# A change to a kernel

A Trainium2 kernel in raw Bass. Each change is traced through the code before it is run; then its result is given, and at the end why.

## The inputs

From the reference program:

~~~python
D_MODEL = 1024
BATCH = 1
SEQ = 512
DEPTH = 1
HEAD_DIM = 64
FOX_HEADS = 8
SB_HEADS = 4
POOL_GROUPS = 4
POOL_WINDOWS = (2, 4, 8, 16)
POOL_GROUP_DIM = 64
FOX_W = FOX_HEADS * HEAD_DIM
SB_W = SB_HEADS * HEAD_DIM
POOL_W = POOL_GROUPS * POOL_GROUP_DIM
D_MIX = FOX_W + POOL_W + SB_W
Q_BLOCK = 128
EPS = 1e-6
NEG = -1e30
IN_SPLITS = (
    FOX_W, FOX_W, FOX_W, FOX_W,
    FOX_HEADS,
    POOL_W, POOL_W,
    SB_W, SB_W, SB_W, SB_W,
)
D_IN = sum(IN_SPLITS)
PLE_DIM = 256
MIX_WIDTH = D_MODEL
ATTN_WIDTH = MIX_WIDTH // 2
CONV_WIDTH = MIX_WIDTH - ATTN_WIDTH
V_DIM = 64
NOPE_DIM = 64
ROPE_DIM = 32
N_ATTN_HEADS = ATTN_WIDTH // V_DIM
Q_RANK = D_MODEL // 4
KV_RANK = D_MODEL // 4
N_CONV_GROUPS = 8
CONV_K = 3
IN_COLS = Q_RANK + KV_RANK + ROPE_DIM + 3 * CONV_WIDTH
D_FF = ((8 * D_MODEL // 3 + 255) // 256) * 256
ROPE_THETA = 10000.0
_drawn_inputs = setup_inputs
def setup_inputs(seed=0):
    out = dict(first_inputs(seed))
    for name, value in second_inputs(seed + 1).items():
        if name != "x":
            out[name + "_2"] = value
    return out
def setup_inputs(seed=0):
    import zlib
    import numpy as np
    out = dict(_drawn_inputs(seed))
    spreads = {}
    factors = {'norm_g': 3.305,
     'q_norm_g': 31.107,
     'k_norm_g': 28.742,
     'pool_scale': 21.964,
     'ple_norm_2': 121.162,
     'mix_pre_norm_2': 8.0,
     'q_norm_2': 8.0,
     'kv_norm_2': 8.0,
     'attn_group_norm_2': 64.0,
     'conv_group_norm_2': 64.0,
     'mix_post_norm_2': 61.913,
     'ffn_pre_norm_2': 45.378,
     'ffn_post_norm_2': 63.124}
    for name, (base, spread) in spreads.items():
        noise = np.random.default_rng([zlib.crc32(name.encode()), seed]).standard_normal(out[name].shape)
        drawn = base * np.exp(spread * noise) if base else spread * noise
        out[name] = __import__('jax').numpy.asarray(drawn.astype(out[name].dtype))
    for name, factor in factors.items():
        out[name] = (out[name] * factor).astype(out[name].dtype)
    return out
~~~

## The kernel

This version passes the check below. Parts that the changes do not touch are left out, as marked.

~~~python
from contextlib import ExitStack
import numpy as np
import concourse.bass as bass
from concourse import mybir
P = 128
F32 = mybir.dt.float32
F32R = mybir.dt.float32r
BF16 = mybir.dt.bfloat16
I32 = mybir.dt.int32
ALU = mybir.AluOpType
ACT = mybir.ActivationFunctionType
AX_X = mybir.AxisListType.X
LOG_EXP = "natural_log_exp_and_others"
S, D = 512, 1024
T = S // P
KD = D // P
HD = 64
FOX_H, SB_H, MLA_H = 8, 4, 8
# ... lines 19 to 21 left out
SF_W = SB_H * HD + FOX_H
LQ_W = RANK + ROPE
UQ_W = MLA_H * QK2
FF = 2816
NF = FF // P
EPS = 1e-6
NEG = -1e30
# ... lines 29 to 35 stand in the diff
SB_ORDER = (0, 1, 3, 2)
SIDE = (5, 7)
OUT2_ORDER = ((0, 0), (0, 1), (1, 0), (2, 0), (3, 0), (1, 1), (2, 1), (3, 1))
CHUNKS = (("fq", 4), ("fv", 4), ("fk", 4), ("sf", 3), ("pg", 2), ("px", 2), ("fg", 4), ("sg", 2), ("sq", 2),
          ("sk", 2), ("out1", 8), ("lq", 3), ("lkv", 2), ("conv", 12), ("uq", 2), ("uk", 1), ("uv", 1),
          ("out2c", 4), ("out2a", 4), ("ple", 2), ("ffn", 2 * NF), ("down", NF), ("pgate", 8))
CH, NCH = {}, 0
for _name, _n in CHUNKS:
    CH[_name] = NCH
# ... lines 45 to 56 left out
def psum_tiles():
    tiles = {}
    for k in range(KD):
        tiles["h1", k] = (4 + k % 4, "dve", None)
    def group(name, banks, drainer, width_chunks, n=T):
        for t in range(n):
            chunk = CH[width_chunks[0]] + width_chunks[1] if t == n - 1 else None
            tiles[name, t] = (banks[t % len(banks)], drainer, chunk)
    group("fq", (0, 1, 2, 3), "act", ("fq", 3))
    group("fv", (4, 5, 6, 7), "act", ("fv", 3))
    for i in range(FOX_H // 2):
        tiles["qT", i] = (4 + i, "act", None)
    group("fk", (0, 1, 2, 3), "act", ("fk", 3))
    tiles["R1", 0] = (7, "dve", None)
    group("sf", (4, 5, 6, 7), "act", ("sf", 2))
    n = 0
    for name in ("pg", "kT", "lfT", "px", "fg", "y", "sg"):
        for i in range({"kT": FOX_H // 2, "lfT": 1, "fg": 4}.get(name, 2)):
            tiles[name, i] = (SIDE[1 - i] if name == "sg" else n % 8, "act" if name == "kT" else "dve",
                              None if name in ("lfT", "y", "kT") else CH[name] + i)
            n += 1
    for name in ("sq", "sk"):
        for i in range(2):
# ... lines 80 to 98 stand in the diff
    group("lkv", (4, 5, 6, 7), "act", ("lkv", 1))
    tiles["R2", 0] = (3, "dve", None)
    n = 0
    for j in range(4):
        for i, name in enumerate(("c", "xv", "b")):
            tiles[name, j] = (n % 8, "dve", CH["conv"] + 3 * j + i)
            n += 1
        for i in range(4 if j == 1 else 0):
            tiles["latT", i] = (n % 8, "act" if i else "dve", None)
# ... lines 108 to 117 left out
    group("uv", (5, 6, 0, 3), "act", ("uv", 0))
# ... lines 119 to 153 left out
def tile_counts(tiles):
    full, drained, before, out = 0, {"act": 0, "dve": 0, "dve_last": 0}, {}, {}
    for key, (bank, drainer, chunk) in tiles.items():
# ... lines 157 to 159 left out
        own = (drainer, drained[drainer])
        out[key] = (bank, ("tile", full) if chunk is None else ("chunk", chunk + 1), before.get(bank), own)
        before[bank] = own
    return out
def hybrid_kernel(nc, x_d, w_d, cols_d, pos_d, wpool_d, pt_d, gains_d, out_d):
    tiles = tile_counts(psum_tiles())
    with ExitStack() as ctx:
        def sb(name, shape, dt=F32):
            return ctx.enter_context(nc.sbuf_tensor(name, shape, dt))
        def sem(name):
            return ctx.enter_context(nc.semaphore(name))
        x = sb("x", [P, T, D])
        h = sb("h", [P, 2, D])
        aT_hi = sb("aT_hi", [P, KD, S], F32R)
        aT_lo = sb("aT_lo", [P, KD, S], F32R)
        raw = sb("raw", [P, RAW, CW])
        w_hi = sb("w_hi", [P, SLOTS, CW], F32R)
        w_lo = sb("w_lo", [P, SLOTS, CW], F32R)
        g_post = sb("g_post", [P, D])
        g_col = sb("g_col", [P, KD])
        g_col2 = sb("g_col2", [P, KD])
        g_col3 = sb("g_col3", [P, KD])
        R = sb("R", [P, S])
# ... lines 183 to 189 stand in the diff
        mask_lt = sb("mask_lt", [P, P], BF16)
        neg_tri = sb("neg_tri", [P, P])
        neg_one = sb("neg_one", [P, P])
        ones = sb("ones", [P, 1])
        cols = sb("cols", [P, NCOL])
        wpool = sb("wpool", [P, 2, P])
        pos_i = sb("pos_i", [P, T], I32)
        pos_f = sb("pos_f", [P, T])
        cs = sb("cs", [P, 2, T, HALF])
        stat = sb("stat", [P, 4, 64])
        negmax = sb("negmax", [P, 8])
        esum = sb("esum", [P, 8])
        erec = sb("erec", [P, 8])
        bank = [ctx.enter_context(nc.psum_tensor(f"bank{i}", [P, 512], F32)) for i in range(8)]
# ... lines 204 to 206 left out
        def view(base, at, *shape):
            v = base[:, at:at + int(np.prod(shape))]
            if len(shape) == 2:
                v = v.rearrange("p (a b) -> p a b", b=shape[1])
# ... lines 211 to 231 left out
        sp = [PT[:, 0, :, :], ar(11296, T, S)]
        az = [PT[:, 1, :, :], ar(13344, T, S)]
        ea = [ar(15392, T, S), ar(17440, T, S)]
# ... lines 235 to 253 left out
        g_col_in, g_col2_in = sem("g_col_in"), sem("g_col2_in")
# ... lines 255 to 265 left out
        hi_made, hi_shared, w_split, w_used = sem("hi_made"), sem("hi_shared"), sem("w_split"), sem("w_used")
        tile_full = sem("tile_full")
# ... lines 268 to 273 left out
        sk_read = sem("sk_read")
        lf_abs, lf_exp, lf_made, cum_made = sem("lf_abs"), sem("lf_exp"), sem("lf_made"), sem("cum_made")
        pooled_made = sem("pooled_made")
        sines = sem("sines")
        angles = sem("angles")
# ... lines 279 to 285 stand in the diff
        lat_scaled, roped, conv_c, conv_y, sq_y = (sem("lat_scaled"), sem("roped"), sem("conv_c"), sem("conv_y"),
                                                   sem("sq_y"))
        sqs_made = sem("sqs_made")
        group_rsqrt, y2_made = sem("group_rsqrt"), sem("y2_made")
        ffn_scaled, ffn_gate, ffn_act = sem("ffn_scaled"), sem("ffn_gate"), sem("ffn_act")
# ... lines 291 to 293 left out
        def full(eng, key):
            kind, n = tiles[key][1]
            eng.wait_ge(tile_full if kind == "tile" else w_used, n)
        def tbank(key):
            return bank[tiles[key][0]]
# ... lines 299 to 301 left out
        def z_tile(i, kb):
            start = 0 if kb == 3 else kb * P
            return bank[3 * (i % 2) + (0, 1, 2, 1)[kb]][:, start:start + S - kb * P]
# ... lines 305 to 331 left out
        def _(pool):
# ... lines 333 to 336 left out
            def masks():
# ... lines 338 to 340 left out
                nc.gpsimd.memset(neg_tri[:, :], -1.0).then_inc(masks_made, 1)
                nc.gpsimd.memset(neg_one[:, :], -1.0).then_inc(masks_made, 1)
# ... lines 343 to 353 left out
            def split_halves(c, s):
                for half in range(2):
                    pool.wait_ge(raw_in[s] if half else w_first_in, 16)
                    at = slice(half * 512, (half + 1) * 512)
                    hi = nc.gpsimd.tensor_scalar(w_hi[:, s, at], raw[:, s, at], 1.0, 1.0, ALU.mult, ALU.mult)
                    hi.then_inc(hi_made if half else w_half, 1)
                    pool.wait_ge(hi_made if half else w_half, 1)
                    lo = nc.gpsimd.tensor_tensor(w_lo[:, s, at], raw[:, s, at], w_hi[:, s, at].bitcast(F32),
                                                 ALU.subtract)
                    lo.then_inc(w_split if half else w_half, 1)
            def split(c, s, shared, first=False, skipped=0, own=0):
                r = s % RAW
                if not shared:
                    pool.wait_ge(raw_in[r], (c - r) * (16 // RAW) + 16)
                    if not first:
                        pool.wait_ge(w_used, c - SLOTS + 1)
# ... lines 370 to 375 left out
                for half in range(2):
                    at = slice(half * 512, (half + 1) * 512)
                    lo = nc.gpsimd.tensor_tensor(w_lo[:, s, at], raw[:, r, at], w_hi[:, s, at].bitcast(F32),
                                                 ALU.subtract)
                lo.then_inc(w_split, 1)
# ... lines 381 to 402 left out
        def _(pe):
            mm = nc.tensor.matmul
            def bank_free(key):
                before = tiles[key][2]
                if before is not None:
                    pe.wait_ge(drained[before[0]], before[1])
            def chunk(c):
                pe.wait_ge(w_split, c + 1)
                return w_hi[:, c % SLOTS, :], w_lo[:, c % SLOTS, :]
            def three(out, st_hi, st_lo, mv_hi, mv_lo, start, stop):
                mm(out, st_hi, mv_hi, start=start, stop=False)
                mm(out, st_hi, mv_lo, start=False, stop=False)
                return mm(out, st_lo, mv_hi, start=False, stop=stop)
            def left(k, t):
                return aT_hi[:, k, t * P:(t + 1) * P], aT_lo[:, k, t * P:(t + 1) * P]
            def weights_moving(keys, chunks, width, k0=0, rows=0, ready=None, late=None, before_last=None):
                def step(n, t, parts):
                    c, ks = chunks[n]
                    hi, lo = parts
# ... lines 422 to 425 left out
                    for kk, k in enumerate(ks):
                        at = slice(kk * width, (kk + 1) * width)
                        st = left(k0 + k, t)
# ... lines 429 to 451 left out
            def weights_still(key, c):
                hi, lo = chunk(c)
# ... lines 454 to 460 left out
            def turn_rows(name, src, ready, base, tiles_of=range(T)):
                for n in range(2 * tiles_of[0], 2 * tiles_of[-1] + 2):
                    t, half = n // 2, n % 2
# ... lines 464 to 474 left out
            def left_ready(n=2 * T):
                split_tiles[0] += n
                pe.wait_ge(mix_lo, split_tiles[0])
            pairs = [(0, (0, 1)), (1, (2, 3)), (2, (4, 5)), (3, (6, 7))]
# ... lines 479 to 487 left out
            def fq_step(t, k, last_of=None):
                at = slice(k % 2 * S, (k % 2 + 1) * S)
                st = left(k, t)
# ... lines 491 to 540 left out
            last.then_inc(tile_full, 1)
# ... lines 542 to 550 left out
            last.then_inc(tile_full, 1)
# ... lines 552 to 554 left out
            for i in range(2):
                pe.wait_ge(pooled_made, i + 1)
                bank_free(("y", i))
                mm(tbank(("y", i))[:, :], wpool[:, i, :], pooled[:, i, :], start=True, stop=True).then_inc(tile_full, 1)
# ... lines 559 to 561 left out
            def softmax_attention(base, heads, width, qT_, kT_, v_, beside, first=None, tail=None):
                steps = heads * T
                def scores(m):
# ... lines 565 to 574 left out
                    mm(out[:, qb * P:kw], ident_b[:, :], mask_le[:, :], start=False, stop=True).then_inc(scored, 1)
# ... lines 576 to 584 left out
                def values(i0):
# ... lines 586 to 589 left out
                    for kb in range(T):
                        for i in (i0, i0 + 1):
                            r0 = (i % 2) * HD
                            last = mm(bank[6][r0:r0 + HD, kb * P:S], v_[:, kb, i * HD:(i + 1) * HD],
                                      pt_of[i % 3][:, kb, kb * P:S], start=(kb == 0), stop=(kb == T - 1),
                                      skip_group_check=True)
# ... lines 596 to 608 left out
            def sqk_piece(m):
                key = (("sq", 0), ("sq", 1), ("sk", 0), ("sk", 1))[m // KD]
                k = m % KD
                hi, lo = chunk(CH["sq"] + m // KD)
# ... lines 613 to 616 left out
                if k == KD - 1:
                    last.then_inc(w_used, 1)
                elif key == ("sk", 1) and k < 6:
                    last.then_inc(sk_read, 1)
            def out1_step(key, t, n, ks, start, end):
                hi, lo = chunk(CH["out1"] + n)
                if start:
                    bank_free((key, t))
                for kk, k in enumerate(ks):
                    st = left(k, t)
                    at = slice(k % 2 * S, (k % 2 + 1) * S)
                    last = three(tbank((key, t))[:, :], st[0], st[1], hi[:, at], lo[:, at], start=(start and kk == 0),
                                 stop=(end and kk == len(ks) - 1))
                if t == T - 1:
                    last.then_inc(w_used, 1)
                elif end:
                    last.then_inc(tile_full, 1)
            def out1_tail(j):
                n, ks = ((0, (0, 1)), (2, (4,)), (2, (5,)))[j]
                left_ready(len(ks))
                out1_step("out1a", 0, n, ks, j == 0, False)
# ... lines 638 to 645 left out
            def z_scores(pair):
                if pair:
                    pe.wait_ge(a_made, 2 * pair * T)
                heads = (2 * pair, 2 * pair + 1)
                for kb in SB_ORDER:
                    for i in heads:
                        mm(z_tile(i, kb)[:, 0:P], ident_b[:, :], mask_lt[:, :], start=(kb != 3), stop=False,
                           skip_group_check=True)
                for kb in SB_ORDER:
                    for i in heads:
                        r0 = (i % 2) * HD
# ... lines 657 to 677 stand in the diff
                if pair == 0:
                    pe.wait_ge(drained["dve"], tiles["out1a", 1][3][1])
                else:
                    pe.wait_ge(sb_drained, pair)
                for kb in range(T):
                    for i in heads:
                        r0 = (i % 2) * HD
                        last = mm(bank[6][r0:r0 + HD, kb * P:S], sf[:, kb, i * HD:(i + 1) * HD],
                                  az[i % 2][:, kb, kb * P:S], start=(kb == 0), stop=(kb == T - 1),
                                  skip_group_check=True)
# ... lines 688 to 694 stand in the diff
            out1_step("out1a", 1, 2, pairs[2][1], False, False)
# ... lines 696 to 730 stand in the diff
                hi, lo = chunk(c)
                if n == 0:
                    bank_free(("lq", t))
                for kk, k in enumerate(ks):
                    at = slice(kk * LQ_W, (kk + 1) * LQ_W)
                    st = left(k, t)
                    last = three(tbank(("lq", t))[:, 0:LQ_W], st[0], st[1], hi[:, at], lo[:, at], start=(k == 0),
                                 stop=(k == KD - 1))
                if t == T - 1:
                    last.then_inc(w_used, 1)
                elif n == 2:
                    last.then_inc(tile_full, 1)
            for n in range(3):
                left_ready(2 if n == 2 else 3)
                for t in range(T - 1):
                    lq_step(n, t)
                if n == 0:
                    turn_rest(6)
                    turn_rest(7)
                    pe.wait_ge(x_new, X_OUT1)
                    for half in range(2):
# ... lines 752 to 756 left out
                        last.then_inc(tile_full, 1)
# ... lines 758 to 767 left out
            last.then_inc(tile_full, 1)
            def turn_lats():
                pe.wait_ge(lat_scaled, 1)
                for i in range(4):
# ... lines 772 to 775 left out
                    last.then_inc(tile_full, 1)
# ... lines 777 to 780 left out
                last.then_inc(tile_full, 1)
# ... lines 782 to 786 left out
            for k in range(2):
                left_ready(1)
                hi, lo = chunk(CH["uq"] + k)
                for t in range(T):
                    for g in range(2):
# ... lines 792 to 795 left out
                        st = left(k, t) if k else (lat_first[:, 0, at], lat_first[:, 1, at])
# ... lines 797 to 799 left out
                        if (t, g) == (T - 1, 1):
                            last.then_inc(w_used, 1)
                        elif k == 1:
                            last.then_inc(tile_full, 1)
            left_ready(2)
            hi, lo = chunk(CH["uk"])
            for i in range(4):
# ... lines 807 to 811 left out
                last.then_inc(w_used if i == 3 else tile_full, 1)
# ... lines 813 to 817 left out
            last.then_inc(tile_full, 1)
# ... lines 819 to 821 left out
            def out2c_piece(m):
                g, t, kk = m // 16, m // 4 % 4, m % 4
                key = ("out2c", g, t)
                hi, lo = chunk(CH["out2c"] + 2 * g + kk // 2)
                if kk == 0:
                    bank_free(key)
                st = left(4 + kk, t)
                at = slice(kk % 2 * 512, (kk % 2 + 1) * 512)
                last = three(tbank(key)[:, :], st[0], st[1], hi[:, at], lo[:, at], start=(kk == 0), stop=(kk == 3))
                if t == T - 1 and kk % 2:
                    last.then_inc(w_used, 1)
                elif kk == 3:
                    last.then_inc(tile_full, 1)
            def out2a_block(t, g, k):
# ... lines 836 to 838 left out
                hi, lo = chunk(CH["out2a"] + 2 * g + k // 2)
                st = left(k, t)
                at = slice(k % 2 * 512, (k % 2 + 1) * 512)
                last = three(tbank(key)[:, :], st[0], st[1], hi[:, at], lo[:, at], start=(k == 0), stop=(k == 3))
                if t == T - 1 and k % 2:
                    last.then_inc(w_used, 1)
                elif k == 3:
                    last.then_inc(tile_full, 1)
# ... lines 847 to 851 left out
            softmax_attention(FOX_H * T, MLA_H, QK2, q2T, k2T, v2, out2c_piece,
                              first=lambda m: pe.wait_ge(drained["act"], tiles["q2T", 2][3][1]),
# ... lines 854 to 881 left out
            for t in range(T):
                for g in range(2):
                    hi, lo = chunk(CH["ple"] + g)
                    bank_free(("ple", g, t))
                    for k in range(2):
                        st = left(4 + k, t)
# ... lines 888 to 893 left out
            def ffn_first():
                for half in range(2):
                    cols_of = slice(half * 256, (half + 1) * 256)
                    for b in range(4):
                        hi, lo = chunk(CH["ffn"] + b)
# ... lines 899 to 997 left out
            def pgate_step(g, t, n, at=slice(0, S), key=None):
                key = key or ("pgate", g, t)
                hi, lo = chunk(CH["pgate"] + 4 * g + n)
# ... lines 1001 to 1004 left out
                for kk, k in enumerate(pairs[n][1]):
                    st = left(k, t)
# ... lines 1007 to 1046 left out
        def _(act_):
# ... lines 1048 to 1050 left out
            def own(ins):
                steps[0] += 1
                ins.then_inc(act_step, 1)
                act_.wait_ge(act_step, steps[0])
# ... lines 1055 to 1058 left out
            def copy(out, in_, scale=1.0):
                return A(out, in_, ACT.Copy, scale=scale)
# ... lines 1061 to 1073 left out
            def turned_hi(name, tiles_of=range(T)):
                for n in range(2 * tiles_of[0], 2 * tiles_of[-1] + 2):
                    t, half = n // 2, n % 2
# ... lines 1077 to 1097 left out
            def qk_rows(name, base):
                for t in range(T):
                    if base and t == 0:
                        act_.wait_ge(tile_full, tiles["qT", FOX_H // 2 - 1][1][1])
                    full(act_, (name, t))
                    copy(qk_raw[:, t, :], tbank((name, t))[:, :], stat[:, 3, t:t + 1]).then_inc(act_step, 1)
# ... lines 1104 to 1112 left out
            def heads_out(name, n, width, dst, scale=None):
                for i in range(n):
                    full(act_, (name, i))
                    drain((name, i), copy(dst[0:width, i, :], tbank((name, i))[0:width, :],
                                          1.0 if scale is None else scale))
            def pairs_out(name, dst, scale):
                for i in range(FOX_H // 2):
                    full(act_, (name, i))
                    copy(dst[0:HD, 2 * i, :], tbank((name, i))[0:HD, :], scale[0:HD])
                    drain((name, i), copy(dst[0:HD, 2 * i + 1, :], tbank((name, i))[HD:P, :], scale[HD:P]))
# ... lines 1123 to 1126 left out
            act_.dma_start(g_col2[:, :], gains_d[1, 0, :].rearrange("(k p) -> p k", p=P),
                            allow_slow_non_contiguous=True).then_inc(g_col2_in, 16)
            rsqrt(slice(16, 48))
            for t in range(T):
                full(act_, ("fv", t))
                drain(("fv", t), copy(fv[:, t, :], tbank(("fv", t))[:, :], stat[:, 3, t:t + 1]))
# ... lines 1133 to 1135 left out
            for t in range(T):
                full(act_, ("sf", t))
                drain(("sf", t), copy(sf[:, t, :], tbank(("sf", t))[:, 0:SF_W], stat[:, 3, t:t + 1]))
# ... lines 1139 to 1187 left out
            act_.wait_ge(tile_full, tiles["y", 1][1][1])
# ... lines 1189 to 1198 left out
            mix_high(2)
            act_.wait_ge(pv_done, FOX_H)
            def sb_logs(i):
                for n, kb in enumerate(SB_ORDER, i * T):
                    e = ea[i % 2][:, kb, kb * P:S]
# ... lines 1204 to 1209 stand in the diff
                    if kb == 0 and i >= 2:
                        act_.wait_ge(sb_full, 2)
                    A(az[i % 2][:, kb, kb * P:S], z_tile(i, kb), ACT.Exp).then_inc(a_made, 1)
# ... lines 1213 to 1226 stand in the diff
            mix_high(7)
            def rest_hi(k):
# ... lines 1229 to 1241 stand in the diff
            for k in range(KD):
                if k % 4 == 0:
                    full(act_, ("h2_last", k // 4))
                split_hi(aT_hi[:, k, 3 * P:S], tbank(("h2_last", k // 4))[:, k % 4 * P:(k % 4 + 1) * P],
                         g_col2[:, k:k + 1])
# ... lines 1247 to 1249 left out
            for name, dst, w, at0 in (("lq", lat_q, LQ_W, 48), ("lkv", lat_kv, RANK, 52)):
                for t in range(T):
                    full(act_, (name, t))
                    own(copy(dst[:, t, :], tbank((name, t))[:, 0:w], stat[:, 3, 4 + t:5 + t]))
# ... lines 1254 to 1256 left out
            for j in range(4):
                if j == 3:
                    act_.wait_ge(w_used, CH["conv"] + 12)
# ... lines 1260 to 1263 left out
                if j == 1:
                    full(act_, ("latT", 0))
                    split_hi(lat_first[:, 0, :], tbank(("latT", 0))[:, :], col("gq2"))
                    for i in range(1, 4):
                        full(act_, ("latT", i))
                        drain(("latT", i), copy(latT[:, i, :], tbank(("latT", i))[:, :]))
# ... lines 1270 to 1278 left out
            for t in range(T):
                for g in range(2):
                    full(act_, ("uq", t, g))
                    drain(("uq", t, g), copy(q2[:, t, g * 384:(g + 1) * 384], tbank(("uq", t, g))[:, 0:384],
                                             QK2 ** -0.5))
            for i in range(4):
                full(act_, ("uk", i))
                own(copy(k2T[0:HD, 2 * i, :], tbank(("uk", i))[0:HD, :]))
                drain(("uk", i), copy(k2T[0:HD, 2 * i + 1, :], tbank(("uk", i))[HD:P, :]))
            for t in range(T):
                full(act_, ("uv", t))
                drain(("uv", t), copy(v2[:, t, :], tbank(("uv", t))[:, :]))
# ... lines 1291 to 1297 left out
            def out2c_out(m):
                if m % 4 == 0 and 0 < m <= 32:
# ... lines 1300 to 1303 left out
                    drain(("out2c", g, t), copy(y2[t][:, g * 512:(g + 1) * 512], tbank(("out2c", g, t))[:, :],
# ... lines 1305 to 1312 left out
            act_.wait_ge(w_used, CH["out2c"] + 4)
            for k in range(2):
                copy(aT_hi[:, 4 + k, :], pe_raw[:, k, :]).then_inc(p_hi, 1)
            def weights_hi(c, s, used=None):
                act_.wait_ge(raw_in[s % RAW], (c - s % RAW) * (16 // RAW) + 16)
                if used is not None:
                    act_.wait_ge(w_used, used)
                copy(w_hi[:, s, :], raw[:, s % RAW, :]).then_inc(hi_shared, 1)
            def next_hi(c):
                weights_hi(c, c % SLOTS, used=c - 3)
            def ple_out(t):
                for g in range(2):
                    full(act_, ("ple", g, t))
                    drain(("ple", g, t), copy(emb[:, t, g * 512:(g + 1) * 512], tbank(("ple", g, t))[:, :]))
            def squares_x(t):
                act_.wait_ge(x_new, X_OUT1 + t + 1)
# ... lines 1329 to 1432 left out
        def _(dve):
            V = nc.vector
            steps, rsq, order, lows, sqn, hn, xn = [0], [0], [0], [0], [0], [0], [0]
            def own(ins):
                steps[0] += 1
                ins.then_inc(dve_step, 1)
                dve.wait_ge(dve_step, steps[0])
# ... lines 1440 to 1443 left out
            def stt(out, in0, scalar, in1, op0, op1):
                return V.scalar_tensor_tensor(out=out, in0=in0, scalar=scalar, in1=in1, op0=op0, op1=op1)
# ... lines 1446 to 1477 left out
            def turned_lo(name, tiles_of=range(T)):
                for n in range(2 * tiles_of[0], 2 * tiles_of[-1] + 2):
                    t, half = n // 2, n % 2
# ... lines 1481 to 1525 left out
            V.tensor_scalar(trn, trn, -1.0, float(np.pi / 2), ALU.mult, ALU.add).then_inc(angles, 1)
# ... lines 1527 to 1536 left out
            stt(lf[:, 1, :], lf[:, 0, :], -1.0, lf[:, 0, :], ALU.mult, ALU.max).then_inc(lf_abs, 1)
            dve.wait_ge(lf_exp, 1)
            stt(lf[:, 2, :], lf[:, 0, :], 0.0, lf[:, 1, :], ALU.min, ALU.subtract).then_inc(lf_made, 1)
# ... lines 1540 to 1573 left out
            for i in range(2):
                full(dve, ("y", i))
                drain(("y", i), stt(gate[:, 4 + i, :], tbank(("y", i))[:, :], col("ps", i), gate[:, 4 + i, :],
# ... lines 1577 to 1603 left out
            def fox_pair(pair):
                dve.wait_ge(pv_done, 2 * pair + 2)
                V.tensor_tensor(gate[:, pair, :], bank[6][:, :], gate[:, pair, :], ALU.mult)\
                    .then_inc(pv_drained, 1)
            def sqk_out(m):
# ... lines 1609 to 1611 left out
                if m % KD == 0 and 0 < m <= 4 * KD:
# ... lines 1613 to 1615 left out
                    drain(key, stt((sqT if i < 2 else skT)[:, i % 2, :], tbank(key)[:, :],
                                   HD ** -0.5 if i < 2 else 1.0, R[:, :], ALU.mult, ALU.mult))
            dve.wait_ge(gate_made, KD)
            softmax_attention(0, FOX_H, fox_pair, sqk_out, lambda: mix_low(2))
            dve.wait_ge(pv_drained, FOX_H // 2)
            def sb_abs(i):
# ... lines 1622 to 1643 stand in the diff
                    .then_inc(sb_drained, 1)
            def add_out1(key, half, t):
                full(dve, (key, t))
                at = x[:, t, half * 512:(half + 1) * 512]
                xn[0] += 1
                V.tensor_tensor(at, at, tbank((key, t))[:, :], ALU.add).then_inc(x_new, 1)
                dve.wait_ge(x_new, xn[0])
                order[0] += 1
# ... lines 1652 to 1691 stand in the diff
                split_lo(("h2_last", k // 4) if k % 4 == 3 else None, aT_lo[:, k, 3 * P:S],
                         tbank(("h2_last", k // 4))[:, k % 4 * P:(k % 4 + 1) * P],
                         aT_hi[:, k, 3 * P:S].bitcast(F32), g_col2[:, k:k + 1])
            sqn[0] += T
            dve.wait_ge(sq_done, sqn[0])
            rsqrt(slice(4, 8), D)
            V.tensor_tensor(stat[:, 2, 4:8], stat[:, 3, 4:8], stat[:, 3, 4:8], ALU.mult).then_inc(r_made, 1)
            dve.wait_ge(drained["act"], tiles["lkv", T - 1][3][1])
# ... lines 1700 to 1705 left out
            def rotate(t1, t2, sn, cn, w):
# ... lines 1707 to 1710 left out
                own(V.tensor_tensor(t1, w[0], w[1], ALU.subtract))
# ... lines 1712 to 1720 left out
            for j in range(4):
# ... lines 1722 to 1738 left out
                if j == 3:
                    dve.wait_ge(w_used, CH["conv"] + 12)
# ... lines 1741 to 1779 left out
            def add_post(t, halves, at, between=None):
# ... lines 1781 to 1786 left out
                V.tensor_tensor(x[:, t, :], x[:, t, :], post_t[:, t % 2, :], ALU.add).then_inc(x_new, 1)
            def out2_half(n):
# ... lines 1789 to 1792 left out
                stt(at, tbank(key)[:, :], stat[:, 3, 56 + t:57 + t], at, ALU.mult, ALU.add).then_inc(y2_made, 1)
# ... lines 1794 to 1911 left out
def cut_moving(w, ks, at=slice(None)):
# ... lines 1913 to 1916 left out
def lay_out_weights(w_in, w_out, w_in2, w_uq, w_ukv, w_out2, w_gate, w_up, w_down, w_ple, w_pgate):
    c = []
    pairs = [(0, 1), (2, 3), (4, 5), (6, 7)]
# ... lines 1920 to 1922 left out
    def moving(w, at, groups):
        c.extend(cut_moving(w, ks, at) for ks in groups)
    def still(w, at, n):
        c.extend(cut_still(w, slice(at + i * P, at + (i + 1) * P)) for i in range(n))
    for at in (fq, fv, fk):
        moving(w_in, slice(at, at + S), pairs)
    moving(np.concatenate([w_in[:, sv:sv + SB_H * HD], w_in[:, ff:ff + FOX_H]], axis=1), slice(None), threes)
    for at, n in ((pg, 2), (px, 2), (fg, 4), (sg, 2), (sq, 2), (sk, 2)):
        still(w_in, at, n)
    for half in (pairs[:3], pairs[3:]):
# ... lines 1933 to 1938 left out
        for at in (cc, cx, cb):
# ... lines 1940 to 1942 left out
    for part in range(2):
        moving(by_head[:, :, part, :].reshape(RANK, 512), slice(None), [(0, 1)])
    for half in (pairs[2:], pairs[:2]):
# ... lines 1946 to 1952 left out
    moving(w_down, slice(None), [(k,) for k in range(NF)])
# ... lines 1954 to 1994 left out
~~~

## The check

Each version is built for the chip and then run in the instruction-level simulator with its race detector on. The run must end, and the outputs must be finite and agree with the reference within bounds. A version can fail by a data race, a semaphore race, a deadlock, NaN or inf, wrong values, a read of memory that it has not written, or a refusal by the build. The simulator fills memory that was never written with NaN and refuses most reads of bytes that still belong to an earlier tile.

## Change 1, to the kernel above

~~~diff
--- before.py
+++ after.py
@@ -29,7 +29,10 @@
 PAD = 16
 WINDOWS = (2, 4, 8, 16)
 KERNEL = 3
-X_OUT1 = 3 * T + 2
+X_OUT1 = 4 * T
+SP_AT = (0, S, 2 * S - P, 2 * S + P)
+SP_SUMS = 2 * S + 2 * P
+Z_CAP = 17.0
 CW = 1024
 SLOTS = 4
 RAW = 2
@@ -80,19 +83,15 @@
             tiles[name, i] = (SIDE[1 - i], "dve", CH[name] + i)
     for t in range(T):
         tiles["out1a", t] = (6 if t == 1 else 7, "dve", CH["out1"] + 2 if t == T - 1 else None)
-    for t in range(2):
-        tiles["out1d", t] = (7, "dve", None)
     for t in range(T):
-        if t == T - 1:
-            for k in range(3):
-                tiles["h2", k] = (k, "dve", None)
+        tiles["out1d", t] = (7, "dve", CH["out1"] + 5 if t == T - 1 else None)
+    for t in range(T):
         tiles["out1b", t] = (4 + t, "dve", CH["out1"] + 6 if t == T - 1 else None)
-        if t == T - 1:
-            for k in range(3, 6):
-                tiles["h2", k] = (k + 1, "dve", None)
+    for t in range(T):
         tiles["out1c", t] = (t, "dve", CH["out1"] + 7 if t == T - 1 else None)
-    for k, bank in ((6, 7), (7, 3)):
-        tiles["h2", k] = (bank, "dve", None)
+        tiles["h2", t] = (4 + t, "dve", None)
+    for k in range(4, KD):
+        tiles["h2", k] = (k - 4, "dve", None)
     for half in range(2):
         tiles["h2_last", half] = (4 + half, "dve", None)
     group("lq", (0, 1, 2, 3), "act", ("lq", 2))
@@ -183,7 +182,11 @@
         lat_first = sb("lat_first", [P, 2, S], F32R)
         PT = sb("PT", [P, 2, T, S])
         sp_sum = sb("sp_sum", [P, 2, 3, P])
+        neg_tri_r = sb("neg_tri_r", [P, P], F32R)
+        neg_one_r = sb("neg_one_r", [P, P], F32R)
+        arena_at = nc.sbuf_base
         arena = sb("arena", [P, 19488])
+        sp_parts = nc.alloc_sbuf_tensor_at("sp_parts", [P, 2, SP_SUMS + 3 * P], F32R, offset=arena_at)
         ident = sb("ident", [P, P])
         ident_b = sb("ident_b", [P, P], BF16)
         mask_le = sb("mask_le", [P, P], BF16)
@@ -279,7 +282,7 @@
         scored, maxed, exped, normed = sem("scored"), sem("maxed"), sem("exped"), sem("normed")
         turned, pt_made, pv_done, pv_drained = sem("turned"), sem("pt_made"), sem("pv_done"), sem("pv_drained")
         z_full, z_abs, z_exp, z_ln, sp_made = sem("z_full"), sem("z_abs"), sem("z_exp"), sem("z_ln"), sem("sp_made")
-        sp_summed = sem("sp_summed")
+        sp_summed, sp_hi, sp_parted, neg_made = sem("sp_summed"), sem("sp_hi"), sem("sp_parted"), sem("neg_made")
         rest_full, a_made, sb_full, sb_drained = sem("rest_full"), sem("a_made"), sem("sb_full"), sem("sb_drained")
         mix_hi, mix_lo = sem("mix_hi"), sem("mix_lo")
         x_new = sem("x_new")
@@ -657,21 +660,25 @@
                         mm(z_tile(i, kb), skT[r0:r0 + HD, pair, kb * P:(kb + 1) * P], sqT[r0:r0 + HD, pair, kb * P:S],
                            start=False, stop=True, skip_group_check=True).then_inc(z_full, 1)
             def rest(i):
-                pe.wait_ge(sp_made, (i + 1) * T)
-                own_sp, sums = sp[i % 2], sp_sum[:, i % 2, :, :]
-                def add(kb, c0, weights, moving, stop=False):
-                    return mm(z_tile(i, kb)[:, c0 - kb * P:c0 - kb * P + moving.shape[-1]], weights[:, :], moving,
-                              start=False, stop=stop, skip_group_check=True)
-                add(0, 0, neg_tri, own_sp[:, 0, :])
-                add(0, P, neg_one, own_sp[:, 1, P:2 * P])
-                pe.wait_ge(sp_summed, 2 * i + 2)
-                add(0, 2 * P, neg_one, sums[:, 1:3, :].rearrange("p a b -> p (a b)"), True).then_inc(rest_full, 1)
-                add(1, P, neg_tri, own_sp[:, 1, P:S])
-                add(1, 2 * P, neg_one, own_sp[:, 2, 2 * P:3 * P])
-                add(1, 3 * P, neg_one, sums[:, 0, :], True).then_inc(rest_full, 1)
-                add(3, 3 * P, neg_tri, own_sp[:, 3, 3 * P:S], True).then_inc(rest_full, 1)
-                add(2, 2 * P, neg_tri, own_sp[:, 2, 2 * P:S])
-                add(2, 3 * P, neg_one, own_sp[:, 3, 3 * P:S], True).then_inc(rest_full, 1)
+                def add(kb, c0, weights, at, width, stop=False):
+                    out = z_tile(i, kb)[:, c0 - kb * P:c0 - kb * P + width]
+                    for part in range(2):
+                        last = mm(out, weights[:, :], sp_parts[:, part, at:at + width], start=False,
+                                  stop=stop and part == 1, skip_group_check=True)
+                    return last
+                if i == 0:
+                    pe.wait_ge(neg_made, 2)
+                pe.wait_ge(sp_parted, 5 * i + 4)
+                add(0, 0, neg_tri_r, SP_AT[0], S)
+                add(0, P, neg_one_r, SP_AT[1], P)
+                pe.wait_ge(sp_parted, 5 * i + 5)
+                add(0, 2 * P, neg_one_r, SP_SUMS + P, 2 * P, True).then_inc(rest_full, 1)
+                add(1, P, neg_tri_r, SP_AT[1], 3 * P)
+                add(1, 2 * P, neg_one_r, SP_AT[2], P)
+                add(1, 3 * P, neg_one_r, SP_SUMS, P, True).then_inc(rest_full, 1)
+                add(3, 3 * P, neg_tri_r, SP_AT[3], P, True).then_inc(rest_full, 1)
+                add(2, 2 * P, neg_tri_r, SP_AT[2], 2 * P)
+                add(2, 3 * P, neg_one_r, SP_AT[3], P, True).then_inc(rest_full, 1)
             def sb_values(pair):
                 heads = (2 * pair, 2 * pair + 1)
                 pe.wait_ge(a_made, (heads[1] + 1) * T)
@@ -688,7 +695,17 @@
                 last.then_inc(sb_full, 2)
             def out1_row(key, t, first):
                 for n in range(first, first + 3):
-                    out1_step(key, t, n, pairs[n % 3][1], n == first, n == first + 2 and key != "out1c")
+                    out1_step(key, t, n, pairs[n % 3][1], n == first, n == first + 2)
+            def out1_last(t, k):
+                if k == 6:
+                    bank_free(("out1b", t))
+                st = left(k, t)
+                hi, lo = chunk(CH["out1"] + 6)
+                at = slice(k % 2 * S, (k % 2 + 1) * S)
+                last = three(tbank(("out1b", t))[:, :], st[0], st[1], hi[:, at], lo[:, at], start=(k == 6),
+                             stop=(k == 7))
+                if k == 7:
+                    last.then_inc(w_used if t == T - 1 else tile_full, 1)
             z_scores(0)
             pe.wait_ge(pv_drained, FOX_H // 2)
             out1_step("out1a", 1, 0, pairs[0][1], True, False)
@@ -696,35 +713,37 @@
             left_ready(2)
             out1_step("out1a", 0, 1, pairs[1][1], False, True)
             out1_step("out1a", 1, 1, pairs[1][1], False, True)
+            out1_row("out1a", 2, 0)
             rest(0)
-            out1_row("out1a", 2, 0)
+            out1_row("out1a", 3, 0)
             rest(1)
-            out1_row("out1a", 3, 0)
+            out1_row("out1d", 0, 3)
             z_scores(1)
             sb_values(0)
-            out1_row("out1d", 0, 3)
+            out1_row("out1d", 1, 3)
             rest(2)
-            out1_row("out1d", 1, 3)
+            out1_row("out1d", 2, 3)
             rest(3)
-            pe.wait_ge(a_made, 3 * T)
-            out1_row("out1c", 2, 3)
+            out1_row("out1d", 3, 3)
             sb_values(1)
-            out1_row("out1c", 3, 3)
-            left_ready(2)
-            pe.wait_ge(sb_drained, SB_H // 2)
+            left_ready(1)
+            for t in (0, 1, 3, 2):
+                if t == 2:
+                    pe.wait_ge(sb_drained, SB_H // 2)
+                out1_last(t, 6)
+            left_ready(1)
+            for t in range(T):
+                out1_last(t, 7)
             def turn_rest(k):
-                pe.wait_ge(x_new, X_OUT1 - 2 - (1 if k < KD // 2 else 0))
+                pe.wait_ge(x_new, X_OUT1 - 1 - (T if k < KD // 2 else 0))
                 bank_free(("h2", k))
                 for t in range(T - 1):
                     last = turn(tbank(("h2", k))[:, t * P:(t + 1) * P], x[:, t, k * P:(k + 1) * P])
                 last.then_inc(tile_full, 1)
             for t in range(T):
-                out1_step("out1b", t, 6, pairs[3][1], True, True)
-                if t == T - 1:
-                    for k in range(3):
-                        turn_rest(k)
-                out1_step("out1c", t, 7, pairs[3][1], t < 2, True)
-            for k in range(3, 6):
+                out1_step("out1c", t, 7, pairs[3][1], True, True)
+                turn_rest(t)
+            for k in (4, 5):
                 turn_rest(k)
             def lq_step(n, t):
                 c, ks = ((CH["lq"], (0, 1, 2)), (CH["lq"] + 1, (3, 4, 5)), (CH["lq"] + 2, (6, 7)))[n]
@@ -1204,6 +1223,15 @@
                     act_.wait_ge(z_abs, n + 1)
                     own(A(e, e, ACT.Exp))
                     A(e, e, ACT.Ln, bias=1.0).then_inc(z_ln, 1)
+            def sp_high(i):
+                if i > 0:
+                    act_.wait_ge(rest_full, i * T)
+                for n, kb in enumerate(SB_ORDER, i * T):
+                    act_.wait_ge(sp_made, n + 1)
+                    copy(sp_parts[:, 0, SP_AT[kb]:SP_AT[kb] + S - kb * P], sp[i % 2][:, kb, kb * P:S])\
+                        .then_inc(sp_hi, 1)
+                act_.wait_ge(sp_summed, 2 * i + 2)
+                copy(sp_parts[:, 0, SP_SUMS:], sp_sum[:, i % 2, :, :].rearrange("p a b -> p (a b)")).then_inc(sp_hi, 1)
             def sb_weights(i):
                 for n, kb in enumerate(SB_ORDER, i * T):
                     act_.wait_ge(rest_full, n + (2 if kb == 1 else 1))
@@ -1213,14 +1241,18 @@
             act_.wait_ge(pv_drained, FOX_H // 2)
             mix_high(3)
             sb_logs(0)
+            sp_high(0)
             sb_logs(1)
+            sp_high(1)
             sb_weights(0)
             sb_weights(1)
             sb_logs(2)
+            sp_high(2)
             act_.wait_ge(w_used, CH["sk"] + 2)
             act_.wait_ge(sb_drained, 1)
             mix_high(6)
             sb_logs(3)
+            sp_high(3)
             sb_weights(2)
             sb_weights(3)
             act_.wait_ge(sb_drained, 2)
@@ -1229,13 +1261,15 @@
                 full(act_, ("h2", k))
                 split_hi(aT_hi[:, k, 0:3 * P], tbank(("h2", k))[:, 0:3 * P], g_col2[:, k:k + 1])
             def squares_x2(t):
-                act_.wait_ge(x_new, X_OUT1 - 2 * T + 2 * (t + 1))
+                act_.wait_ge(x_new, X_OUT1 - T + t + 1)
                 squares(x[:, t, :], 4 + t)
+            act_.wait_ge(g_col2_in, 16)
+            for k in range(4):
+                rest_hi(k)
             squares_x2(0)
+            rest_hi(4)
+            rest_hi(5)
             squares_x2(1)
-            act_.wait_ge(g_col2_in, 16)
-            for k in range(6):
-                rest_hi(k)
             squares_x2(2)
             rest_hi(6)
             rest_hi(7)
@@ -1622,22 +1656,27 @@
                 for n, kb in enumerate(SB_ORDER, i * T):
                     pos = 2 * (n % T + (kb == 1)) + i % 2 + 1
                     dve.wait_ge(z_full, i // 2 * 2 * T + pos)
-                    if kb == 0 and i >= 2:
-                        dve.wait_ge(rest_full, (i - 1) * T)
-                    r, z = sp[i % 2][:, kb, kb * P:S], z_tile(i, kb)
-                    own(V.tensor_scalar(r, z, 0.0, None, ALU.max))
-                    stt(ea[i % 2][:, kb, kb * P:S], r, -2.0, z, ALU.mult, ALU.add).then_inc(z_abs, 1)
+                    V.tensor_scalar(ea[i % 2][:, kb, kb * P:S], z_tile(i, kb), Z_CAP, None, ALU.min).then_inc(z_abs, 1)
             def sb_softplus(i):
                 for n, kb in enumerate(SB_ORDER, i * T):
                     dve.wait_ge(z_ln, n + 1)
-                    r = sp[i % 2][:, kb, kb * P:S]
-                    V.tensor_tensor(r, r, ea[i % 2][:, kb, kb * P:S], ALU.add).then_inc(sp_made, 1)
+                    V.tensor_tensor(sp[i % 2][:, kb, kb * P:S], z_tile(i, kb), ea[i % 2][:, kb, kb * P:S], ALU.max)\
+                        .then_inc(sp_made, 1)
                 dve.wait_ge(sp_made, (i + 1) * T)
                 own_sp, sums = sp[i % 2], sp_sum[:, i % 2, :, :]
                 own(V.tensor_tensor(sums[:, 0, :], own_sp[:, 2, 3 * P:S], own_sp[:, 3, 3 * P:S], ALU.add))
                 V.tensor_tensor(sums[:, 1, :], own_sp[:, 1, 2 * P:3 * P], own_sp[:, 2, 2 * P:3 * P], ALU.add)\
                     .then_inc(sp_summed, 1)
                 V.tensor_tensor(sums[:, 2, :], own_sp[:, 1, 3 * P:S], sums[:, 0, :], ALU.add).then_inc(sp_summed, 1)
+            def sp_low(i):
+                for n, kb in enumerate(SB_ORDER, 5 * i):
+                    dve.wait_ge(sp_hi, n + 1)
+                    at = slice(SP_AT[kb], SP_AT[kb] + S - kb * P)
+                    V.tensor_tensor(sp_parts[:, 1, at], sp[i % 2][:, kb, kb * P:S], sp_parts[:, 0, at].bitcast(F32),
+                                    ALU.subtract).then_inc(sp_parted, 1)
+                dve.wait_ge(sp_hi, 5 * i + 5)
+                V.tensor_tensor(sp_parts[:, 1, SP_SUMS:], sp_sum[:, i % 2, :, :].rearrange("p a b -> p (a b)"),
+                                sp_parts[:, 0, SP_SUMS:].bitcast(F32), ALU.subtract).then_inc(sp_parted, 1)
             def sb_out(pair):
                 dve.wait_ge(sb_full, 2 * pair + 2)
                 V.tensor_tensor(gate[:, 6 + pair, :], bank[6][:, :], gate[:, 6 + pair, :], ALU.mult)\
@@ -1652,40 +1691,44 @@
                 assert tiles[key, t][3] == ("dve", order[0]), key
                 V.sem_inc(drained["dve"], 1)
             dve.wait_ge(drained["dve"], order[0])
+            V.tensor_copy(neg_tri_r[:, :], neg_tri[:, :]).then_inc(neg_made, 1)
+            V.tensor_copy(neg_one_r[:, :], neg_one[:, :]).then_inc(neg_made, 1)
             sb_abs(0)
             mix_low(3)
             sb_softplus(0)
             add_out1("out1a", 0, 0)
+            sp_low(0)
             sb_abs(1)
-            sb_softplus(1)
             add_out1("out1a", 0, 1)
             add_out1("out1a", 0, 2)
+            sb_softplus(1)
+            sp_low(1)
             add_out1("out1a", 0, 3)
+            add_out1("out1d", 1, 0)
             sb_abs(2)
+            sb_abs(3)
             sb_out(0)
             sb_softplus(2)
-            add_out1("out1d", 1, 0)
-            sb_abs(3)
+            sp_low(2)
+            add_out1("out1d", 1, 1)
             mix_low(6)
             sb_softplus(3)
-            add_out1("out1d", 1, 1)
+            sp_low(3)
+            add_out1("out1d", 1, 2)
+            add_out1("out1d", 1, 3)
             sb_out(1)
             mix_low(7)
             def rest_lo(k):
                 split_lo(("h2", k), aT_lo[:, k, 0:3 * P], tbank(("h2", k))[:, 0:3 * P],
                          aT_hi[:, k, 0:3 * P].bitcast(F32), g_col2[:, k:k + 1])
-            for t in range(T - 1):
+            dve.wait_ge(g_col2_in, 16)
+            for t in range(T):
                 add_out1("out1b", 0, t)
+            for t in range(T):
                 add_out1("out1c", 1, t)
-            dve.wait_ge(g_col2_in, 16)
-            for k in range(3):
+                rest_lo(t)
+            for k in range(4, KD):
                 rest_lo(k)
-            add_out1("out1b", 0, T - 1)
-            for k in range(3, 6):
-                rest_lo(k)
-            add_out1("out1c", 1, T - 1)
-            rest_lo(6)
-            rest_lo(7)
             for k in range(KD):
                 if k % 4 == 0:
                     dve.wait_ge(mix_hi, lows[0] + 4)
~~~

### Trace

1. Hunks, in diff order.
 - Constants: X_OUT1 14 → 16; SP_AT = (0, 512, 896, 1152); SP_SUMS = 1280; Z_CAP.
 - Tile table: out1d has four tiles in bank 7; out1b t in bank 4+t; out1c t in bank t, each followed by h2 t in bank 4+t; then h2 4..7 in banks 0..3.
 - Buffers: neg_tri_r, neg_one_r; sp_parts [P, 2, 1664] placed at the arena's start.
 - Semaphores: sp_hi, sp_parted, neg_made.
 - PE: `rest` uses sp_parts; `out1_row` and new `out1_last`; new issue order; `turn_rest` thresholds.
 - ACT: `sp_high`; reordered `rest_hi` and `squares_x2`.
 - DVE: `sb_abs` with min, `sb_softplus` with max, `sp_low`; reordered adds and `rest_lo`.

2. Does X_OUT1 = 16 agree with the adds? Each `add_out1` raises x_new by one: out1a 1..4, out1d 5..8, out1b 9..12, out1c 13..16. `turn_rest` for k < 4 waits 16-1-4 = 11, which is half 0 for t = 0..2. For k >= 4 it waits 15, which is half 1 for t = 0..2. `squares_x2(t)` waits 13+t. All agree.

3. Do the sp_parts ranges overlap? Widths 512, 384, 256, 128 at 0, 512, 896, 1152 end at 1280; sums occupy 1280..1663. `add(0, 2P, ..., SP_SUMS + P, 2P)` reads sums 1 and 2; `add(1, 3P, ..., SP_SUMS, P)` reads sum 0. These match the removed operands. Part 0 comes from ACT and part 1 from DVE, both as F32R, before `sp_parted` lets PE read.

4. Is the single sp_parts buffer reused safely? `sp_high(i)` waits `rest_full, i * T`; the fourth increment of `rest(i-1)` is on its last matmul, and the Trainium skill's TensorE page says matmuls complete in program order. `sp_low(i)` follows `sp_hi`, so part 1 is covered too. Which arena views lie in the first 3328 words is in left out lines, so an overlap with another live view is not decided here.

5. Does removing the `rest_full` wait in `sb_abs` expose sp? PE no longer reads sp. ACT's read of sp[0] for head 0 ends with sp_hi = 4, which DVE awaits in `sp_low(0)` before `sb_softplus(2)` writes sp[0] again. ea[1] for head 3 is rewritten after DVE awaited sp_made = 8. Closed.

6. Is the softplus finite and right? ea = ln(1 + exp(min(z, 17))), at most about ln(2.4e7). The max with z returns z above the cap. A masked z near -1e30 gives exp 0, ln 1 = 0, max 0. z is read again by `sb_softplus`; PE adds to that tile only after sp_parted 5i+4, past all four reads. Closed.

7. Does the attention section advance? PE `rest(0)` waits sp_parted 4 and 5. DVE reaches `sp_low(0)` after `add_out1("out1a", 0, 0)`, whose tile PE finished earlier. ACT's `sp_high(1)` needs rest_full 4, and PE gets there after out1a 2, which only needs out1a 0 drained. `sp_low(2)` needs rest_full 8, from `rest(1)`; `sp_low(3)` needs rest_full 12, from `rest(2)`, which precedes out1d 2. out1d 3 needs out1d 2 drained; DVE adds it after `sp_low(3)`, while PE already issued it before `rest(3)`. No cycle.

8. Does `out1_last` enter banks still in use? Banks 4 and 5 held z; PE passed a_made 16 in `sb_values(1)`. Bank 7 goes through `bank_free`, which waits for out1d 3. Bank 6 waits sb_drained 2, met by DVE's `sb_out(1)`. The order (0, 1, 3, 2) puts t = 2 last at k = 6; at k = 7 increments come in order t = 0, 1, 2 with t = 3 on w_used, as the table says.

9. Do the drain counts match the DVE order? Table: out1a, out1d, out1b, then out1c t, h2 t alternating, then h2 4..7. DVE: same sequence. PE's tile_full order, out1c 0, h2 0, out1c 1, ..., also agrees.

10. Now the banks after the new h2 tiles. The table puts `tiles["h2", k] = (k - 4, "dve", None)`: h2 4 in bank 0, h2 5 in bank 1, h2 6 in bank 2, h2 7 in bank 3. The next group is unchanged: `group("lq", (0, 1, 2, 3), "act", ("lq", 2))`, so lq 0, 1, 2 take banks 0, 1, 2. In `tile_counts`, `before.get(bank)` is the previous tile of the bank in table order, so the predecessor of lq 2 is h2 6 with DVE's drain count for it. h2_last uses banks 4 and 5 and does not come between.

11. What does PE issue? After out1c and h2 0..3 it runs `for k in (4, 5): turn_rest(k)`. Then the unchanged loop: at n = 0, `left_ready(3)`, `for t in range(T - 1): lq_step(n, t)`, and only then `turn_rest(6)` and `turn_rest(7)`.
 - lq_step(0, 0): `bank_free(("lq", 0))` waits for h2 4 drained. PE already issued h2 4; ACT `rest_hi(4)` and DVE `rest_lo(4)` proceed. Passes.
 - lq_step(0, 1): waits for h2 5 drained. Passes likewise.
 - lq_step(0, 2): waits `drained["dve"]` up to h2 6's count.

12. Can that count arrive? DVE's seventh `rest_lo` passes the key ("h2", 6), and ACT's `rest_hi(6)` does `full(act_, ("h2", 6))`. Both depend on the tile_full increment in `turn_rest(6)`, which PE has queued behind lq_step(0, 2). DVE counts one drain per tile in table order, so the tiles before h2 6 leave the count exactly one short; every later DVE tile sits behind h2 6 on the same queue. Nothing else closes the gap.

13. Was this order safe before? The old table put h2 6 in bank 7 and h2 7 in bank 3; the last tiles in banks 0..2 were out1c 0..2, already issued. lq 3, in bank 3, is outside the `range(T - 1)` loop. So the move of h2 6 to bank 2 makes the cycle. Does the diff move `turn_rest(6)`? The loop lies after the PE hunk and appears nowhere as changed.

14. Weighing. The sums, buffer reuse and attention order close; only the arena overlap is undecided. The wait in step 12 holds on every schedule: PE waits for DVE to drain h2 6, and DVE waits for PE to write it. The forecast is a hang at lq_step(0, 2).

Verdict before the run: it deadlocks (chance of passing: 4 in 100).

### Result

The version deadlocked.

~~~text
DeadlockException: Deadlock detected!
simulate(): machine quiescent with 34 timeline(s) still parked — deadlock:
  core 0 I-181: parked on SemWait { wait: SyncWait { sync_type: semaphore, id: 127, ant_name: Some("w_used"), wait_mode: sem_ge_reg, wait_value: None, wait_reg: Some("Pool_tmp_178") }, receive_overhead_ns: 8 }
  core 0 I-1976: parked on SemWait { wait: SyncWait { sync_type: semaphore, id: 130, ant_name: Some("drained_dve"), wait_mode: sem_ge_imm, wait_value: Some(49), wait_reg: None }, receive_overhead_ns: 29 }
  core 0 I-5022: parked on SemWait { wait: SyncWait { sync_type: semaphore, id: 128, ant_name: Some("tile_full"), wait_mode: sem_ge_imm, wait_value: Some(51), wait_reg: None }, receive_overhead_ns: 8 }
[cut]
~~~

## Trying a fix

Steps 10 to 13 found this fault. The PE wait `drained_dve` 49 is the drain of h2 6, ahead of lq 2; the `tile_full` 51 wait is for h2 6 itself, whose `turn_rest(6)` is queued behind. Issuing h2 6 and 7 before the lq steps cures it and keeps the new bank table.

~~~diff
--- before.py
+++ after.py
@@ -744,5 +744,5 @@
                 out1_step("out1c", t, 7, pairs[3][1], True, True)
                 turn_rest(t)
-            for k in (4, 5):
+            for k in range(4, KD):
                 turn_rest(k)
             def lq_step(n, t):
@@ -765,6 +765,4 @@
                     lq_step(n, t)
                 if n == 0:
-                    turn_rest(6)
-                    turn_rest(7)
                     pe.wait_ge(x_new, X_OUT1)
                     for half in range(2):
~~~

h2 6 and h2 7 need only x_new 15 and the drains of out1c 2 and out1c 3, all reachable before any lq tile. The table order and all counts stay the same, since h2 6 and 7 still precede h2_last. The aT reads of out1c still come first. The remaining risk is what the hang may have hidden: an overlap of `sp_parts` with another arena view, or a race or hang in left-out lines. Chance of passing: 85 in 100.

The patched version passed the check.

The run confirms that issuing h2 6 and h2 7 before the lq steps ends the hang; the patched version was not run on a chip. It cures the fault and keeps the new bank table. It gives up the first lq steps as work ahead of those turns. Another place is the table: h2 6 in bank 7 again, not run. "Steps 10 to 13" is too wide: step 13 misstates the old table.

## Why change 1 failed

The deciding rule, one in-order PE stream with a wait ahead of its own producer, comes from the code. Before the change, lq 0, 1, 2 followed h2 0, 1, 2 in their banks, and PE had turned those before the lq loop. On a chip (not run) the failing version would hang too: the Trainium skill's hang page lists unsatisfiable semaphore waits as a cause.

The trace in hindsight. Steps 10 to 12 decided the case. Step 13 is false where it says "the last tiles in banks 0..2 were out1c 0..2". In the old table h2 0..2 came at t = 3, after out1c 0..2, so h2 0..2 were last there. The arena overlap left open in step 4 rested on left-out lines; the patched version keeps `sp_parts` in the same place and passed, so the simulator found nothing there, and the chip stays untested.

To carry over. When a change moves tiles to other PSUM banks, list for each bank the predecessor of every later tile, and check that the engine that waits for its drain has already issued the instruction that fills it.
